# A change to a kernel

A Trainium2 kernel in raw Bass for eight cores. Each change is traced through the code before it is run; then its result is given, and at the end why.

## The inputs

From the reference program:

~~~python
D_MODEL = 1024
BATCH = 4
SEQ = 4096
DEPTH = 1
N_META = 16
CONV_WIDTH = D_MODEL
CONV_KERNEL = 31
POOL_WIDTH = D_MODEL
POOL_WINDOWS = (2, 4, 8, 16)
N_POOL_GROUPS = len(POOL_WINDOWS)
POOL_GROUP_DIM = POOL_WIDTH // N_POOL_GROUPS
N_BRANCHES = 2
D_FF = int(math.ceil(8 * D_MODEL / 3 / 256) * 256)
D_IN = 2 * CONV_WIDTH + POOL_WIDTH + N_BRANCHES * D_MODEL
RMS_EPS = 1e-6
LN_EPS = 1e-5
kernel_name = "hybrid_conv_pool_gated_encoder_block"
def setup_inputs(seed: int = 0) -> dict:
    key = jax.random.key(seed)
    ks = jax.random.split(key, 24)
    f32 = jnp.float32
    L, D = DEPTH, D_MODEL
    def nrm(k, shape, fan_in):
        return jax.random.normal(k, shape, f32) * (fan_in ** -0.5)
    def gain(k, shape):
        return 1.0 + 0.05 * jax.random.normal(k, shape, f32)
    return {
        "x": jax.random.normal(ks[0], (BATCH, SEQ, D), f32),
        "meta_tokens": jax.random.normal(ks[1], (N_META, D), f32),
        "g_mix": gain(ks[2], (L, D)),
        "w_in": nrm(ks[3], (L, D, D_IN), D),
        "b_gate": 0.02 * jax.random.normal(ks[4], (L, N_BRANCHES * D), f32),
        "w_dw": nrm(ks[5], (L, CONV_KERNEL, CONV_WIDTH), CONV_KERNEL),
        "b_dw": 0.02 * jax.random.normal(ks[6], (L, CONV_WIDTH), f32),
        "ln_g": gain(ks[7], (L, CONV_WIDTH)),
        "ln_b": 0.02 * jax.random.normal(ks[8], (L, CONV_WIDTH), f32),
        "w_conv_out": nrm(ks[9], (L, CONV_WIDTH, D), CONV_WIDTH),
        "w_pool": nrm(ks[10], (L, N_POOL_GROUPS, POOL_GROUP_DIM, POOL_GROUP_DIM), POOL_GROUP_DIM),
        "pool_scale": gain(ks[11], (L, POOL_WIDTH)),
        "w_pool_out": nrm(ks[12], (L, POOL_WIDTH, D), POOL_WIDTH),
        "w_o": nrm(ks[13], (L, D, D), D),
        "g_ffn": gain(ks[14], (L, D)),
        "w_ffn_gate": nrm(ks[15], (L, D, D_FF), D),
        "w_ffn_up": nrm(ks[16], (L, D, D_FF), D),
        "w_ffn_down": nrm(ks[17], (L, D_FF, D), D_FF),
        "g_final": gain(ks[18], (D,)),
    }
~~~

## The kernel

This version passes the check below. Parts that the changes do not touch are left out, as marked.

~~~python
import numpy as np
import ml_dtypes
import concourse.bass as bass
import concourse.mybir as mybir
from concourse.bass_utils import run_bass_kernel_spmd
F32 = mybir.dt.float32
BF16 = mybir.dt.bfloat16
ALU = mybir.AluOpType
AF = mybir.ActivationFunctionType
D = 1024
KC = 8
SEQ = 4096
BATCH = 4
NMETA = 16
DFF = 2816
NFC = DFF // 128
NCORES = 8
TOK = 2048
TT = 1024
NT = TOK // TT
NB = 2
HALO = 16
HALF = (TOK + 2 * HALO) // 2
HW = 528
XROWS = TOK + 2 * HALO
WINS = (2, 4, 8, 16)
RMS_EPS = 1e-6
LN_EPS = 1e-5
RING = 16
UNIT = 1024
REPN = 7 * HW + 524
ROWT = 104
NROW = XROWS // ROWT
BLK = 416
NBLK = XROWS // BLK
PC_BGA, PC_BGB, PC_LNG, PC_LNB, PC_PSC, PC_BDW, PC_EPS = 0, 8, 16, 32, 48, 56, 72
PC_COLS = 73
P1_STEPS = """
v3 v3 p6 v3 x2 v3 x2 v3 x2 k0
v4 x2 v4 x2 v4 p7 v4 x2 k1
v4 x2 v5 x2 v5 x2 v5 x2 p4 k2
v5 x2 v5 x2 v6 x4 p5 k3
v6 x2 v6 x2 v6 x2 v6 x2 k4
v7 v7 p2 x1 v7 x2 k5
v7 x2 v7 x1 k6
p3 x3 c7 x3 S1 e7 p0/ T p0/ S2 x2 S3 x2 n0 n1 p1 n2 n3 x4 M n4 n5 n6 n7
""".split()
NSG = 4
PE_VT = (6, 7)
def schedule():
    st = [("gain",), ("chain", 0, 0), ("chain", 0, 1), ("prod", 0, 0)]
    def row(n):
        if n + 2 < NROW:
            st.append(("chain", 0, n + 2))
        st.append(("ut", 0, n))
        if n + 1 < NROW:
            st.append(("prod", 0, n + 1))
    for n in range(4):
        row(n)
    for b in range(NBLK):
        for c, more in ((0, (4,)), (1, (5,)), (2, (6, 7))):
            st.append(("vg", 0, c, b))
            for d in more:
                if 4 * b + d < NROW:
                    row(4 * b + d)
    st += [("vgdone", 0, c) for c in range(3)] + [("upark", 0)]
    blocks, due = {}, []
    def pools(c, k):
        for _ in range(k):
            b = blocks[c] = blocks.get(c, -1) + 1
            st.append(("pool", 0, c, b))
        if b == NBLK - 1:
            due.extend(("pass", 0, c, half, j) for half in range(2) for j in range(c // 2 + 2))
    for s in P1_STEPS:
        k = int(s[1:2] or 0) if s not in ("T", "M") else 0
        if s[0] == "v":
            b = blocks[s] = blocks.get(s, -1) + 1
            st.append(("vg", 0, k, b))
            if b == NBLK - 1:
                st.append(("vgdone", 0, k))
        elif s[0] == "p":
            pools(k, NBLK if len(s) == 2 else 2 if k not in blocks else 3)
        elif s[0] == "x":
            st.extend(due[:k])
            del due[:k]
        elif s[0] == "k":
            st += [("conv", 0, k, 0), ("conv", 0, k, 1)]
        elif s == "M":
            st += [("merge", 0, g) for g in range(4)]
        else:
            st += [{"c": ("conv", 0, k, 0), "e": ("conv", 0, k, 1), "S": ("S%d" % k, 0), "T": ("stats", 0), "n": ("norm", 0, k)}[s[0]]]
    assert not due
    st.append(("S1", 1))
    pairs = [(c, b) for c in range(KC) for b in range(NB)]
    for i in range(NT):
        st += [("gates", i) + p for p in pairs[:NSG]]
        if i == 0:
            st += [("stats", 1), ("S2", 1), ("S3", 1), ("aload", 0, 0), ("aload", 0, 1), ("spark", 1)]
        st += [("po", i) + p for p in pairs[:2]]
        for n, p in enumerate(pairs):
            st.append(("co", i) + p)
            if n + NSG < 16:
                st.append(("gates", i) + pairs[n + NSG])
            if n + 2 < 16:
                st.append(("po", i) + pairs[n + 2])
            if n == 9:
                st += [("xres", i, t) for t in range(3)]
        for s in range(8):
            st.append(("wo", i, s))
            if s:
                st.append(("vchain", i, s - 1))
            if s:
                st.append(("vprod", i, s - 1))
        st += [("vchain", i, 7), ("wodone", i), ("ffn", i, 0, 0), ("ffn", i, 1, 0), ("vt", i, 6), ("vprod", i, 7), ("vt", i, 7),
               ("ffn", i, 0, 1), ("ffn", i, 1, 1)]
        nxt = i + 1 < NT
        if nxt:
            st += [("uload", i + 1), ("sload", 1), ("dload", 1, 0), ("dload", 1, 1)]
        for f in range(2, NFC):
            st += [("ffn", i, f, 0), ("ffn", i, f, 1)]
            if nxt and f % 2 == 1 and f < 19:
                c = (f - 3) // 2
                st.append(("norm", 1, c))
                if c + 2 < KC:
                    st.append(("dload", 1, c + 2))
# ... lines 126 to 130 left out
STEPS = schedule()
def units_of(st):
    k, a = st[0], st[1:]
    if k == "vg":
        return [f"gate{a[1]}", f"val{a[1]}"]
    if k == "co":
        return [f"co{a[1]}"]
    if k == "wo":
        return [f"wo{c}" for c in range(KC)]
    if k == "ffn":
        return [f"fg{a[1]}", f"fu{a[1]}"]
    if k == "down":
        return [f"fd{a[1]}_{t}" for t in range(NFC // 2)]
    names = {"pool": ("pool",), "conv": ("cw",), "gates": ("gA", "gB"), "merge": ("pw", "qw")}.get(k, ())
    return [f"{n}{a[1]}" for n in names]
# ... lines 146 to 172 left out
GROUPS = [g for st in STEPS for g in groups_of(st)]
G = {key: n for n, (key, _) in enumerate(GROUPS)}
ORD = {}
for _key, _stream in GROUPS:
    ORD[_key] = 1 + sum(s == _stream for _, s in GROUPS[:G[_key]])
SEQ_U = []
FREE = {}
# ... lines 180 to 186 left out
TAKE = {k: li for li, k in enumerate(SEQ_U)}
UNITS = list(dict.fromkeys(n for _, n in SEQ_U))
NU = len(UNITS)
SLOW = {(i, f"fd0_{t}"): (NFC // 2) * i + t + 1 for i in range(NT) for t in range(NFC // 2)}
LAST_USE = {}
for _n, _st in enumerate(STEPS):
    for _u in units_of(_st):
        LAST_USE[_st[1], _u] = _n
NORMS = []
SQUARES = []
# ... lines 197 to 208 left out
NI = {k: n for n, k in enumerate(NORMS)}
SI = {k: n for n, k in enumerate(SQUARES)}
VROWS = [k for k in NORMS if k[0] == "v"]
UB = {k: n % 3 for n, k in enumerate(VROWS)}
BY_PE = {k for k in VROWS if k[2] in PE_VT}
TR = {k: 16 * sum(x not in BY_PE and UB[x] == UB[k] for x in VROWS[:n + 1]) for n, k in enumerate(VROWS)}
VG = [st[1:] for st in STEPS if st[0] == "vg"]
POOLS = list(dict.fromkeys(st[2] for st in STEPS if st[0] == "pool"))
PO_N = {c: n for n, c in enumerate(POOLS)}
PASSES = {c: 2 * sum(x // 2 + 1 for x in POOLS[:n]) for n, c in enumerate(POOLS)}
AT = (0, 1, 2, 0, 1, 0, 1, 0)
AT_N = [sum(AT[x] == AT[c] for x in range(c + 1)) for c in range(KC)]
CV = [st[2:] for st in STEPS if st[0] == "conv"]
SUMS = [cv for cv in CV if cv[0]]
XUSES = (3, 3, 2)
def sg_before(a):
    n = VG.index(a)
    return max(0, n - 1)
def build_nc():
    nc = bass.Bass("TRN2", target_bir_lowering=False)
    xe = nc.dram_tensor("xe", [XROWS, D], F32, kind="ExternalInput")
    wst = nc.dram_tensor("wst", [NU, 128, UNIT], F32, kind="ExternalInput")
    wpt_d = nc.dram_tensor("wpt", [128, 4 * 512], F32, kind="ExternalInput")
    pc_d = nc.dram_tensor("pc", [128, PC_COLS], F32, kind="ExternalInput")
    gb_d = nc.dram_tensor("gb", [128, 3 * D], F32, kind="ExternalInput")
    id_d = nc.dram_tensor("ident", [128, 128], BF16, kind="ExternalInput")
    sel_d = nc.dram_tensor("sel", [128, 128], F32, kind="ExternalInput")
    ic_d = nc.dram_tensor("invc", [128, 32], F32, kind="ExternalInput")
    a_d = nc.dram_tensor("a_scr", [NT * KC, 2, 128, HW], BF16, kind="Internal")
    u_d = nc.dram_tensor("u_scr", [128, KC, NB, 512], BF16, kind="Internal")
    m_d = nc.dram_tensor("m_scr", [KC, 128, NB * 512], BF16, kind="Internal")
    n_d = nc.dram_tensor("n_scr", [NT * KC, 128, 1024], BF16, kind="Internal")
    c_d = nc.dram_tensor("c_scr", [KC, 128, 1024], F32, kind="Internal")
    s_d = nc.dram_tensor("s_scr", [2, 128, 512], F32, kind="Internal")
    gm_d = nc.dram_tensor("gm", [1, D], F32, kind="ExternalInput")
    out_d = nc.dram_tensor("out", [TOK, D], F32, kind="ExternalOutput")
    base0 = (nc.sbuf_base + 63) // 64 * 64
    top = nc.sbuf_top
    def alloc_at(name, shape, dt, off):
        return nc.alloc_sbuf_tensor_at(name, list(shape), dt, offset=off)
    class Area:
        def __init__(self, start, end):
            self.cur = start
            self.end = end
        def get(self, name, shape, dt):
            size = int(np.prod(shape[1:])) * mybir.dt.size(dt)
            off = self.cur
            self.cur += (size + 63) // 64 * 64
            assert self.cur <= self.end, (name, self.cur, self.end)
            return alloc_at(name, shape, dt, off)
        def hole(self, size):
            off = self.cur
            self.cur += size
            assert self.cur <= self.end, (size, self.cur, self.end)
            return Area(off, off + size)
# ... lines 264 to 271 left out
    stats = fix.get("stats", [128, len(NORMS), 4], F32)
# ... lines 273 to 291 left out
    x0 = [alloc_at(f"x0_{s}", [128, D], F32, r_d.cur + 4 * D * s) for s in range(8)]
# ... lines 293 to 298 left out
    rep = [r_rep.get(f"rep{i}", [128, 8 * HW], BF16) for i in range(2)]
# ... lines 300 to 320 left out
    sq = r_s.get("sq", [128, 2, 512], F32)
# ... lines 322 to 324 left out
    mean = r_n.get("mean", [128, 512], F32)
    rstd = r_n.get("rstd", [128, 512], F32)
# ... lines 327 to 334 left out
    psum = [nc.alloc_psum_tensor(f"ps{i}", [128, 512], F32) for i in range(8)]
    def bank(key):
        return psum[G[key] % 8]
    def sem(name):
        return nc.alloc_semaphore(name)
    s_mm, s_dt = sem("s_mm"), sem("s_dt")
    s_ev = {name: sem("s_" + name) for name in dict.fromkeys(x for _, x in GROUPS)}
    s_sq, s_me, s_rs, s_nrm = sem("s_sq"), sem("s_me"), sem("s_rs"), sem("s_nrm")
    s_cq, s_acc, s_sum = sem("s_cq"), sem("s_acc"), sem("s_sum")
    s_pass, s_edge, s_m2T, s_mB = (sem("s_" + x) for x in ("pass", "edge", "m2T", "mB"))
    s_const, s_wps = sem("s_const"), sem("s_wps")
    s_mean, s_root, s_rstd, s_sub, s_mul, s_swish = (sem("s_" + x) for x in ("mean", "root", "rstd", "sub", "mul", "swish"))
    s_mg = sem("s_mg")
    d_sp, d_sl = sem("d_sp"), sem("d_sl")
    d_cp = [sem(f"d_cp{i}") for i in range(2)]
    d_cl = [sem(f"d_cl{i}") for i in range(2)]
    d_gm = sem("d_gm")
# ... lines 352 to 356 left out
    d_x0 = [sem(f"d_x0{i}") for i in range(8)]
    d_out = [sem(f"d_out{i}") for i in range(8)]
    d_as = [[sem(f"d_as{i}{b}") for b in range(3)] for i in range(NT)]
    d_rep = [sem(f"d_rep{i}") for i in range(2)]
    d_n = [[sem(f"d_n{i}{c}") for c in range(KC)] for i in range(NT)]
    d_act = [sem(f"d_act{o}") for o in range(2)]
    d_up, d_ub, d_m2 = sem("d_up"), sem("d_ub"), sem("d_m2")
    d_mp = [sem(f"d_mp{i}") for i in range(2)]
    d_tr = [sem(f"d_tr{i}") for i in range(3)]
    def wt(i, name):
        return ring[TAKE[i, name] % RING]
    def pcc(col, c):
        return pc[:, col + c:col + c + 1]
    def conv_out(c, hf):
        return dB[c % 2] if hf else d_sb[:, c, :, :]
    def ln_in(i, c):
        return (lb[c % 2][:], lbh[c % 2][:]) if i else (d_sb[:, c, :, :], ash[:, c, :, :])
    def added(c, hf):
        return 2 * (SUMS.index((c, hf)) + 1)
    def stat(key):
        n = NI[key]
        return [stats[:, n, k:k + 1] for k in range(4)]
    def norm_rows(key):
        return ROWT if key[0] == "u" else 128
    def tensor_program(e):
        def begin(key):
            g = G[key]
            if g >= 8:
                before, stream = GROUPS[g - 8]
                e.wait_ge(s_ev[stream], ORD[before])
            return psum[g % 8]
        def have(i, name):
            li = TAKE[i, name]
            e.wait_ge(d_w[li % RING], 16 * (li // RING + 1))
            return ring[li % RING]
        def mm8(out, w, rhs_of):
            for k in range(KC):
                m = e.matmul(out, lhsT=w[:, k * 128:(k + 1) * 128], rhs=rhs_of(k), start=(k == 0), stop=(k == KC - 1))
            return m
        u2 = uT[:].rearrange("p k a m -> p k (a m)")
        for st in STEPS:
# ... lines 398 to 410 left out
            elif kind == "vg":
                c, b = st[2], st[3]
                e.wait_ge(s_ev["ut"], 4 * b + 4)
                for name in ("gate", "val"):
                    w = have(i, f"{name}{c}")
                    o = begin((name,) + st[1:])
                    mm8(o[:, 0:BLK], w, lambda k: u2[:, k, b * BLK:(b + 1) * BLK]).then_inc(s_mm, 1)
            elif kind == "gain":
                e.wait_ge(s_const, 2)
                e.wait_ge(d_gm, 16)
                for h in range(2):
# ... lines 422 to 425 left out
                w = have(i, f"pool{c}")
                o = begin(st)
                mm8(o[:, 0:BLK], w, lambda k: u2[:, k, b * BLK:(b + 1) * BLK]).then_inc(s_mm, 1)
            elif kind == "conv":
                c, n = st[2], st[3]
                w = have(i, f"cw{c}")
                e.wait_ge(d_rep[n], 32 * (c + 1))
                for r in range(2):
                    o = begin(("conv", i, c, n, r))
                    for q in range(4):
                        for j in range(4):
                            g = 4 * r + j
                            m = e.matmul(o[32 * j:32 * j + 32, :], lhsT=w[:, (4 * g + q) * 32:(4 * g + q) * 32 + 32],
# ... lines 439 to 509 left out
            elif kind == "down":
                h, q = st[2], st[3]
                if h == 0:
                    e.wait_ge(s_ev["fT"], ORD["fu", i, NFC - 1, q])
                tiles = range(4 * q, 4 * q + 4)
                def part(s, o, t):
                    w = have(i, f"fd{h}_{t}") if q == 0 and s == 0 else wt(i, f"fd{h}_{t}")
                    for j in range(2):
                        m = e.matmul(o[:], lhsT=fT[:, 2 * t + j, s * 128:(s + 1) * 128], rhs=w[:, j * 512:(j + 1) * 512],
                                     start=(t == 0 and j == 0), stop=(t == NFC // 2 - 1 and j == 1))
                    return m
# ... lines 521 to 535 left out
    def scalar_program(e):
        def square(key, src, n, acc, scratch):
            if SI[key] > 0:
                e.wait_ge(s_sq, SI[key])
            e.activation(out=scratch, in_=src, func=AF.Square, scale=1.0 / 32.0, accum_out=acc[0:n, :]).then_inc(s_sq, 1)
        for st in STEPS:
            kind, i = st[0], st[1] if len(st) > 1 else 0
            if kind == "gain":
                for h in range(2):
                    e.wait_ge(s_mm, G["gain", h] + 1)
                    e.activation(out=gb[:, 0, h * 512:(h + 1) * 512], in_=bank(("gain", h))[:], func=AF.Copy).then_inc(s_ev["gain"], 1)
            elif kind == "chain":
                idx = st[2]
                e.wait_ge(d_x0[idx % 8], 16 * (idx // 8 + 1))
                square(("u", i, idx), x0[idx % 8][0:ROWT, :], ROWT, stat(("u", i, idx))[0], sqj0[0:ROWT, :])
            elif kind == "upark":
                e.wait_ge(d_wpt, 16)
                e.wait_ge(d_pc, 16)
                for g in range(4):
                    for ee in range(2):
                        x = e.activation(out=wps[:, g, ee * 256:ee * 256 + 256], in_=wpt[:, g, ee * 256:ee * 256 + 256],
                                         func=AF.Copy, scale=pcc(PC_PSC, 2 * g + ee))
                    x.then_inc(s_wps, 1)
                e.activation(out=hbg[:], in_=pc[:, PC_BGA:PC_BGA + 16], func=AF.Copy, scale=0.5).then_inc(s_wps, 1)
            elif kind == "vchain":
                s = st[2]
                e.wait_ge(s_ev["wo"], ORD["wo", i, s, 1])
                square(("v", i, s), h1[s][:], 128, stat(("v", i, s))[0], sqj[:])
            elif kind in ("ut", "vt"):
# ... lines 565 to 568 left out
                src3 = bank(st).bitcast(BF16)[:].rearrange("p (k c) -> p k c", k=KC)[:, :, 0:n]
                e.activation(out=dst[:, :, c0:c0 + n], in_=src3, func=AF.Copy).then_inc(s_ev[kind], 1)
            elif kind == "vg":
                key = ("gate",) + st[1:]
# ... lines 573 to 575 left out
                e.activation(out=sg[VG.index(st[1:]) % 2][:], in_=bank(key)[:, 0:BLK], func=AF.Tanh,
                             scale=0.5).then_inc(s_ev["sg"], 1)
            elif kind == "pool":
                c, b = st[2], st[3]
# ... lines 580 to 583 left out
                e.wait_ge(s_mm, G[st] + 1)
                e.activation(out=p2[:, b * BLK:(b + 1) * BLK], in_=bank(st)[:, 0:BLK], func=AF.Copy).then_inc(s_ev["psb"], 1)
            elif kind == "conv":
                c, hf = st[2], st[3]
# ... lines 588 to 593 left out
                for r in range(2):
                    key = ("conv", i, c, hf, r)
                    e.wait_ge(s_mm, G[key] + 1)
                    e.activation(out=conv_out(c, hf)[:, r, :], in_=bank(key)[:], func=AF.Identity, bias=pcc(PC_BDW, 2 * c + r),
                                 scale=0.5).then_inc(s_ev["dv"], 1)
                if c == 0:
                    dst = acc_qB if hf else acc_q
# ... lines 601 to 604 left out
                e.wait_ge(s_ev["dv"], ORD["conv", i, c, hf, 1])
                e.activation(out=dst[:], in_=conv_out(c, hf)[:] if hf else conv_out(c, hf), func=AF.Square).then_inc(s_cq, 1)
            elif kind == "merge":
                g = st[2]
                for k2 in range(2):
                    for h in range(2):
                        key = ("merge", i, g, k2, h)
                        e.wait_ge(s_mm, G[key] + 1)
                        e.activation(out=wm[:, 2 * g + k2, h * 512:(h + 1) * 512], in_=bank(key)[:],
                                     func=AF.Copy).then_inc(s_ev["wm"], 1)
            elif kind == "stats":
                key = ("st", i, 0)
                e.wait_ge(s_acc, added(KC - 1, i))
                if i:
                    e.wait_ge(s_mul, KC)
                e.wait_ge(s_mm, G[key] + 1)
                e.activation(out=mean[:], in_=bank(key)[:], func=AF.Copy, scale=1.0 / D).then_inc(s_mean, 1)
                e.activation(out=rstd[:], in_=bank(key)[:], func=AF.Square, scale=1.0 / D).then_inc(s_ev["msq"], 1)
            elif kind == "S2":
                e.wait_ge(s_ev["var"], i + 1)
                e.activation(out=rstd[:], in_=rstd[:], func=AF.Sqrt, bias=pcc(PC_EPS, 0), scale=1.0).then_inc(s_root, 1)
            elif kind == "norm":
                c = st[2]
                e.wait_ge(s_mul, KC * i + c + 1)
                src, dst = ln_in(i, c)
                for r in range(2):
                    e.activation(out=dst[:, r, 0:512], in_=src[:, r, :], func=AF.Silu, bias=pcc(PC_LNB, 2 * c + r),
                                 scale=pcc(PC_LNG, 2 * c + r)).then_inc(s_swish, 1)
            elif kind == "gates":
                c, b = st[2], st[3]
                n = 2 * c + b
                if n == 0:
                    e.wait_ge(s_wps, 5)
                    if i == 0:
                        e.wait_ge(s_ev["aT"], len(VG))
                        for half in range(2):
                            for k in range(2):
                                e.wait_ge(d_as[half][k], 16 * AT.count(k))
                        for k in range(2):
                            e.wait_ge(d_mp[k], 64)
                    else:
                        e.wait_ge(s_ev["fT"], ORD["fu", i - 1, NFC - 1, 1])
                if n >= NSG:
                    e.wait_ge(s_mg, 16 * i + n - NSG + 1)
                for ab in range(2):
                    key = ("g",) + st[1:] + (ab,)
                    e.wait_ge(s_mm, G[key] + 1)
                    e.activation(out=(sgA, sgB)[ab][n % NSG][:], in_=bank(key)[:], func=AF.Tanh,
                                 bias=hbg[:, 8 * ab + c:8 * ab + c + 1], scale=0.5).then_inc(s_ev["gt"], 1)
            elif kind == "ffn":
                key = ("fg",) + st[1:]
# ... lines 656 to 658 left out
                e.wait_ge(s_mm, G[key] + 1)
                e.activation(out=sgf[(n - 1) % 3][:], in_=bank(key)[:], func=AF.Silu).then_inc(s_ev["sgf"], 1)
            elif kind == "down":
                h, q = st[2], st[3]
# ... lines 663 to 665 left out
    def vector_program(e):
        def mean_eps(key):
            n = norm_rows(key)
            ms, rs, me, _ = stat(key)
            e.wait_ge(s_sq, SI[key] + 1)
            e.tensor_scalar(out=me[0:n, :], in0=ms[0:n, :], scalar1=RMS_EPS, scalar2=None, op0=ALU.add).then_inc(s_me, 1)
        def product(key, src, dst, n, g_ap):
            rs = stat(key)[1]
            e.wait_ge(s_rs, NI[key] + 1)
            return e.scalar_tensor_tensor(out=dst, in0=src, scalar=rs[0:n, :], in1=g_ap, op0=ALU.mult, op1=ALU.mult)
        for st in STEPS:
# ... lines 677 to 679 left out
            elif kind == "prod":
                idx = st[2]
                if idx == 0:
                    e.wait_ge(s_ev["gain"], 2)
                e.wait_ge(d_x0[idx % 8], 16 * (idx // 8 + 1))
                if idx >= 4:
                    e.wait_ge(s_mm, G["ut", 0, idx - 4] + 1)
                product(("u", i, idx), x0[idx % 8][0:ROWT, :], ub0[idx % 4][0:ROWT, :], ROWT, gb[0:ROWT, 0, :]).then_inc(s_nrm, 1)
            elif kind == "vchain":
                mean_eps(("v", i, st[2]))
# ... lines 690 to 725 left out
            elif kind == "pass":
# ... lines 727 to 755 left out
                else:
# ... lines 757 to 762 left out
                    if n >= 2:
                        e.wait_ge(d_mp[n % 2], 16 * (n // 2))
                    e.scalar_tensor_tensor(out=mb[n % 2][:], in0=sums, scalar=1.0 / w, in1=psb[:, :, 520:1032],
                                           op0=ALU.mult, op1=ALU.subtract).then_inc(s_edge, 1)
# ... lines 767 to 774 left out
                e.wait_ge(s_acc, added(KC - 1, i))
                for acc in (acc_sB, acc_qB) if i else (acc_s, acc_q):
                    e.tensor_tensor(out=acc[:, 0, :], in0=acc[:, 0, :], in1=acc[:, 1, :], op=ALU.add).then_inc(s_sum, 1)
            elif kind == "S2":
                e.wait_ge(s_ev["msq"], i + 1)
                e.wait_ge(s_mm, G["st", i, 1] + 1)
                e.scalar_tensor_tensor(out=rstd[:], in0=bank(("st", i, 1))[:], scalar=1.0 / D, in1=rstd[:],
                                       op0=ALU.mult, op1=ALU.subtract).then_inc(s_ev["var"], 1)
            elif kind == "S3":
                e.wait_ge(s_root, i + 1)
                e.reciprocal(out=rstd[:], in_=rstd[:]).then_inc(s_rstd, 1)
            elif kind == "norm":
                c = st[2]
                n = KC * i + c + 1
                mn, rs = (meanB, rstdB) if i else (mean, rstd)
                if i:
                    if c == 0:
                        e.wait_ge(d_sl, 32)
                    e.wait_ge(d_cl[c % 2], 16 * (c // 2 + 1))
                elif c == 0:
                    e.wait_ge(s_mean, 1)
                    e.wait_ge(s_rstd, 1)
                    e.wait_ge(s_cq, CV.index((KC - 1, 0)) + 1)
                t = ln_in(i, c)[0]
                e.tensor_tensor(out=t, in0=t, in1=mn[:].unsqueeze(1).to_broadcast([128, 2, 512]), op=ALU.subtract).then_inc(s_sub, 1)
                e.wait_ge(s_sub, n)
                e.tensor_tensor(out=t, in0=t, in1=rs[:].unsqueeze(1).to_broadcast([128, 2, 512]), op=ALU.mult).then_inc(s_mul, 1)
            elif kind == "po":
                n = 2 * st[2] + st[3]
                t = sgB[n % NSG][:]
                e.wait_ge(s_ev["gt"], ORD[("g",) + st[1:] + (1,)])
                e.wait_ge(s_mm, G[st] + 1)
                e.scalar_tensor_tensor(out=t, in0=t, scalar=1.0, in1=bank(st)[:], op0=ALU.add, op1=ALU.mult).then_inc(s_ev["po"], 1)
            elif kind == "co":
                c, b = st[2], st[3]
# ... lines 810 to 813 left out
                e.scalar_tensor_tensor(out=ta, in0=ta, scalar=1.0, in1=bank(st)[:], op0=ALU.add,
                                       op1=ALU.mult).then_inc(s_ev["co"], 1)
                e.wait_ge(s_ev["po"], ORD[("po",) + st[1:]])
                e.wait_ge(s_ev["co"], ORD[st])
                e.tensor_tensor(out=mT[i][:, c, b * 512:(b + 1) * 512], in0=ta, in1=tb, op=ALU.add).then_inc(s_mg, 1)
# ... lines 819 to 829 left out
                    e.wait_ge(s_mm, G[key] + 1)
                    e.scalar_tensor_tensor(out=h1[s][:, hs], in0=bank(key)[:], scalar=0.5, in1=xt[i][s % 3][:, hs],
                                           op0=ALU.mult, op1=ALU.add).then_inc(s_ev["wo"], 1)
            elif kind == "ffn":
                f, b = st[2], st[3]
                key = ("fu",) + st[1:]
                e.wait_ge(s_ev["sgf"], ORD[("fg",) + st[1:]])
                e.wait_ge(s_mm, G[key] + 1)
                e.tensor_tensor(out=fT[:, f, b * 512:(b + 1) * 512], in0=bank(key)[:], in1=sgf[(ORD[key] - 1) % 3][:],
                                op=ALU.mult).then_inc(s_ev["fT"], 1)
            elif kind == "down":
                h, q = st[2], st[3]
                tiles = range(4 * q, 4 * q + 4)
                def add(s):
                    ho = h1[s][:, h * 512:(h + 1) * 512]
                    key = ("down", i, h, s)
                    if h == 0:
                        e.wait_ge(s_sq, SI["v", i, s] + 1)
                        e.wait_ge(s_nrm, NI["v", i, s] + 1)
                    e.wait_ge(s_mm, G[key] + 1)
                    e.tensor_tensor(out=ho, in0=bank(key)[:], in1=ho, op=ALU.add).then_inc(s_ev["dn"], 1)
                def both(s):
                    ms, _, me, mt = stat(("f", i, s))
                    e.wait_ge(s_sq, SI["f", i, s, 1] + 1)
                    e.scalar_tensor_tensor(out=me, in0=ms, scalar=RMS_EPS, in1=mt, op0=ALU.add, op1=ALU.add).then_inc(s_me, 1)
                def last(s):
                    if i == 0 and s == 0:
                        e.wait_ge(d_gb[2], 16)
                    for p in range(2):
                        ho = h1[s][:, p * 512:(p + 1) * 512]
                        x = product(("f", i, s), ho, ho, 128, gb[:, 0, p * 512:(p + 1) * 512])
                        x.then_inc(s_nrm if p else s_fp, 1)
# ... lines 862 to 876 left out
    def gpsimd_program(e):
        todo = [0]
        def weights(k):
            for li in range(todo[0], min(todo[0] + k, len(SEQ_U))):
                if li >= RING:
                    before = SEQ_U[li - RING]
                    if before in SLOW and not before[1].endswith(f"_{NFC // 2 - 1}"):
                        e.wait_ge(s_dt, SLOW[before] - before[0])
                    else:
                        e.wait_ge(s_mm, FREE[before])
                e.dma_start(out=ring[li % RING][:], in_=wst.ap()[UNITS.index(SEQ_U[li][1])]).then_inc(d_w[li % RING], 16)
            todo[0] = min(todo[0] + k, len(SEQ_U))
        def power(key):
            n = norm_rows(key)
            _, rs, me, _ = stat(key)
            e.wait_ge(s_me, NI[key] + 1)
            e.tensor_tensor(out=rs[0:n, :], in0=me[0:n, :], in1=nhalf[0:n, 0:1], op=ALU.pow).then_inc(s_rs, 1)
        e.memset(ones[:], 1.0).then_inc(s_const, 1)
        e.memset(nhalf[:], -0.5).then_inc(s_const, 1)
        weights(2)
        e.wait_ge(s_const, 2)
        for n, st in enumerate(STEPS):
            kind, i = st[0], st[1] if len(st) > 1 else 0
            if kind == "chain":
                power(("u", i, st[2]))
                if st[2] in (0, 2, 6, 9, 12, 15, 18):
                    weights(2)
            elif kind == "vchain":
                power(("v", i, st[2]))
            elif kind == "down" and st[2] == 1:
                for s in range(4 * st[3], 4 * st[3] + 4):
                    power(("f", i, s))
            weights(sum(LAST_USE[st[1], u] == n for u in units_of(st)))
    def sync_program(e):
        def x_load(idx):
            if idx >= 8:
                e.wait_ge(s_nrm, NI["u", 0, idx - 8] + 1)
            if idx >= 4:
                e.wait_ge(d_x0[(idx - 4) % 8], 16 * ((idx - 4) // 8 + 1))
            r = ROWT * idx
            src = bass.AP(xe, (r // HALF + 2 * (r % HALF)) * D, [[2 * D, ROWT], [1, D]])
            e.dma_start(out=x0[idx % 8][0:ROWT, :], in_=src).then_inc(d_x0[idx % 8], 16)
        def res_load(i, s):
            if s >= 3:
                e.wait_ge(s_ev["wo"], ORD["wo", i, s - 3, 1])
            elif i:
                e.wait_ge(s_mm, G["down", i - 1, 1, 7] + 1)
            else:
                e.wait_ge(s_ev["var"], NT)
            r0 = i * TT + HALO + s // 4 + 256 * (s % 4)
            e.dma_start(out=xt[i][s % 3][:], in_=bass.AP(xe, r0 * D, [[2 * D, 128], [1, D]])).then_inc(d_xt[s % 3], 16)
        def store_a(c):
            e.wait_ge(s_ev["aT"], max(ORD["val", 0, c, b] for b in range(NBLK)))
            for half in range(2):
                e.dma_start(out=a_d.ap()[KC * half + c].rearrange("a p m -> p a m"),
                            in_=aT[AT[c]][:, :, 512 * half:512 * half + HW]).then_inc(d_as[half][AT[c]], 16)
        def load_rep(c, hf):
            if c:
                e.wait_ge(s_mm, G["conv", 0, c - 1, hf, 1] + 1)
            e.wait_ge(d_as[hf][AT[c]], 16 * AT_N[c])
            for a in range(2):
                src = bass.AP(a_d, ((KC * hf + c) * 2 + a) * 128 * HW + 1 - a, [[8 * HW, 16], [1, 4], [1, REPN]])
                e.dma_start(out=rep[hf][64 * a:64 * a + 64, 0:REPN], in_=src).then_inc(d_rep[hf], 16)
        e.dma_start(out=grow[:], in_=gm_d.ap()).then_inc(d_gm, 16)
        x_load(0)
        e.dma_start(out=ident[:], in_=id_d.ap()).then_inc(d_id, 16)
        for idx in range(1, NROW):
            x_load(idx)
        e.dma_start(out=pc[:], in_=pc_d.ap()).then_inc(d_pc, 16)
        e.dma_start(out=wpt[:], in_=wpt_d.ap().rearrange("p (g c) -> p g c", g=4)).then_inc(d_wpt, 16)
        e.dma_start(out=sel[:], in_=sel_d.ap()).then_inc(d_sel, 16)
        e.dma_start(out=invc[:], in_=ic_d.ap().rearrange("p (g o c) -> p g o c", g=4, o=2)).then_inc(d_ic, 16)
        for st in STEPS:
            kind, i = st[0], st[1] if len(st) > 1 else 0
# ... lines 951 to 955 left out
            elif kind == "upark":
                e.wait_ge(s_ev["ut"], NROW)
                e.dma_start(out=u_d.ap(), in_=uT[:, :, :, 520:1032]).then_inc(d_up, 16)
            elif kind == "conv":
                c, hf = st[2], st[3]
                if c + 1 < KC:
                    load_rep(c + 1, hf)
                if hf:
                    e.wait_ge(s_ev["dv"], ORD["conv", i, c, hf, 1])
                    e.dma_start(out=c_d.ap()[c].rearrange("p (r m) -> p r m", r=2), in_=dB[c % 2][:]).then_inc(d_cp[c % 2], 16)
            elif kind == "pass" and st[3] == 1 and st[4] == st[2] // 2 + 1:
                n = PO_N[st[2]]
                e.wait_ge(s_mB, n + 1)
                e.dma_start(out=m_d.ap()[st[2]], in_=mb[n % 2][:].rearrange("p o m -> p (o m)")).then_inc(d_mp[n % 2], 16)
            elif kind == "norm":
                c = st[2]
                e.wait_ge(s_swish, 2 * (KC * i + c + 1))
                e.dma_start(out=n_d.ap()[KC * i + c].rearrange("p (r m) -> p r m", r=2),
                            in_=ln_in(i, c)[1][:, :, 0:512]).then_inc(d_n[i][c], 16)
            elif kind == "spark":
                e.wait_ge(s_mean, 2)
                e.dma_start(out=s_d.ap()[0], in_=mean[:]).then_inc(d_sp, 16)
                e.wait_ge(s_rstd, 2)
                e.dma_start(out=s_d.ap()[1], in_=rstd[:]).then_inc(d_sp, 16)
                for k in (1, 2):
                    e.dma_start(out=gb[:, k % 2, :], in_=gb_d.ap()[:, k * D:(k + 1) * D]).then_inc(d_gb[k], 16)
            elif kind == "sload":
                e.wait_ge(s_ev["wo"], ORD["wo", 0, 7, 1])
                e.wait_ge(d_sp, 32)
                e.dma_start(out=meanB[:], in_=s_d.ap()[0]).then_inc(d_sl, 16)
                e.dma_start(out=rstdB[:], in_=s_d.ap()[1]).then_inc(d_sl, 16)
            elif kind == "dload":
                c = st[2]
                if c >= 2:
                    e.wait_ge(d_n[1][c - 2], 16)
                else:
                    e.wait_ge(d_cp[c], 64)
                e.dma_start(out=lb[c % 2][:], in_=c_d.ap()[c].rearrange("p (r m) -> p r m", r=2)).then_inc(d_cl[c % 2], 16)
            elif kind == "aload":
                o = st[2]
# ... lines 996 to 1001 left out
                for c in range(KC):
                    e.wait_ge(d_n[i][c], 16)
                    src = bass.AP(n_d, (KC * i + c) * 131072 + 16384 * o, [[512, 32], [32768, 4], [1, 512]])
                    e.dma_start(out=actT[i][:, c, o, :], in_=src).then_inc(d_act[o], 16)
            elif kind == "uload":
                e.wait_ge(s_mm, G["wo", i - 1, 7, 1] + 1)
                e.wait_ge(d_up, 16)
                e.dma_start(out=uB[:], in_=u_d.ap()).then_inc(d_ub, 16)
            elif kind == "mload":
                e.wait_ge(s_mm, G["fu", i - 1, NFC - 1, 1] + 1)
                for k in range(2):
                    e.wait_ge(d_mp[k], 64)
                e.dma_start(out=m2T[:].rearrange("p c o m -> p c (o m)"), in_=m_d.ap().rearrange("c p n -> p c n")).then_inc(d_m2, 16)
            elif kind == "xres":
                res_load(i, st[2])
# ... lines 1017 to 1030 left out
        for s in range(8):
            e.wait_ge(d_out[s], 32 * NT)
    with nc.Block() as block:
        block.tensor(tensor_program)
# ... lines 1035 to 1039 left out
def _weight_units(inputs):
    f32 = np.float32
    def sl(w, c0):
        return np.asarray(w, f32)[0][:, c0:c0 + 128].reshape(KC, 128, 128).transpose(1, 0, 2).reshape(128, UNIT)
# ... lines 1044 to 1046 left out
    wst = np.zeros((NU, 128, UNIT), f32)
    for n, name in enumerate(UNITS):
        key = name.rstrip("0123456789")
# ... lines 1050 to 1054 left out
        idx = int(name[len(key):])
        if key in ("pw", "qw"):
# ... lines 1057 to 1060 left out
        elif key == "cw":
# ... lines 1062 to 1066 left out
                    for q in range(4):
                        for o in range(2):
                            k = 2 * (4 * q + sh) + (2 - a) - o - 1
                            if 0 <= k < 31:
                                for g in range(8):
                                    m[a, ch, sh, g, q, o, ch] = taps[k, :, g]
            wst[n] = m.reshape(128, UNIT)
        else:
            w, c0 = where[key]
            wst[n] = sl(inputs[w], c0 + 128 * idx)
    return wst
def _host_inputs(inputs):
    f32 = np.float32
    x = np.asarray(inputs["x"], f32)
    meta = np.asarray(inputs["meta_tokens"], f32)
    def fm(v):
        return np.ascontiguousarray(np.asarray(v, f32).reshape(KC, 128).T)
# ... lines 1084 to 1100 left out
    T = SEQ + NMETA
    shared = {"wst": _weight_units(inputs), "gm": np.ascontiguousarray(gb[0:1, 0:D]), "pc": pc, "gb": gb, "ident": ident, "sel": sel.reshape(128, 128),
              "wpt": np.ascontiguousarray(wpt)}
    maps = []
    for core in range(NCORES):
        b, half = core // 2, core % 2
        xe = np.zeros((XROWS, D), f32)
# ... lines 1108 to 1125 left out
_NC_CACHE = {}
def kernel(**inputs):
    maps = _host_inputs(inputs)
    if "nc" not in _NC_CACHE:
        _NC_CACHE["nc"] = build_nc()
    nc = _NC_CACHE["nc"]
    res = run_bass_kernel_spmd(nc, maps, core_ids=list(range(NCORES)))
    out = np.empty((BATCH, SEQ, D), np.float32)
    for core in range(NCORES):
        b, half = core // 2, core % 2
        out[b, half * TOK:(half + 1) * TOK] = res.results[core]["out"]
    return out
~~~

## The check

Each version is built for the chip and then run in the instruction-level simulator with its race detector on. The run must end, and the outputs must be finite and agree with the reference within bounds. A version can fail by a data race, a semaphore race, a deadlock, NaN or inf, wrong values, a read of memory that it has not written, or a refusal by the build. The simulator fills memory that was never written with NaN and refuses most reads of bytes that still belong to an earlier tile. The race detector takes semaphore waits and drains, with what follows from them, as order. Queue order serves between TensorE's matmuls and transposes, except in the row-tile case below; on another engine it does not order a compute instruction's write after an earlier compute instruction's read, whatever the distance. It also counts as data races, when nothing orders them, two engines on one PSUM bank and 32-partition quadrant, reads included; two matmuls from different row tiles of one tiling mode into one bank and quadrant; and two Pool instructions in which different Q7 cores both read or both write the same 16 partitions, the cores being counted from each operand's start partition. A wait on an engine's compute instruction covers its earlier compute instructions. Most reads of SBUF or PSUM bytes last written under another tensor's name are refused, padding included.

## Change 1, to the kernel above

~~~diff
--- before.py
+++ after.py
@@ -36,34 +36,38 @@
 PC_BGA, PC_BGB, PC_LNG, PC_LNB, PC_PSC, PC_BDW, PC_EPS = 0, 8, 16, 32, 48, 56, 72
 PC_COLS = 73
 P1_STEPS = """
-v3 v3 p6 v3 x2 v3 x2 v3 x2 k0
-v4 x2 v4 x2 v4 p7 v4 x2 k1
-v4 x2 v5 x2 v5 x2 v5 x2 p4 k2
-v5 x2 v5 x2 v6 x4 p5 k3
-v6 x2 v6 x2 v6 x2 v6 x2 k4
-v7 v7 p2 x1 v7 x2 k5
-v7 x2 v7 x1 k6
-p3 x3 c7 x3 S1 e7 p0/ T p0/ S2 x2 S3 x2 n0 n1 p1 n2 n3 x4 M n4 n5 n6 n7
+v3 v3 y p6 v3 x2 v3 x2 v3 x2 k0
+v4 x2 v4 x2 y v4 p7 v4 x2 k1
+v4 x2 v5 x2 y v5 x2 v5 x2 p4 k2
+v5 x2 v5 x2 y v6 x4 p5 k3
+v6 x2 v6 x2 y v6 x2 v6 x2 k4
+v7 v7 p2 x1 y v7 x2 k5
+v7 x2 y v7 x1 k6
+p3 y x3 c7 S1 x3 e7 p0/ T p0/ Z1 S2 S3 Z Z2 n0 n1 M n2 n3 x4 g0 g1 g2 n4 n5 p1 n6 n7 Z3 x4
 """.split()
 NSG = 4
 PE_VT = (6, 7)
 def schedule():
-    st = [("gain",), ("chain", 0, 0), ("chain", 0, 1), ("prod", 0, 0)]
+    st = [("gain",), ("chain", 0, 0), ("chain", 0, 1), ("chain", 0, 2), ("prod", 0, 0), ("prod", 0, 1)]
     def row(n):
+        if n + 3 < NROW:
+            st.append(("chain", 0, n + 3))
+        st.append(("ut", 0, n))
         if n + 2 < NROW:
-            st.append(("chain", 0, n + 2))
-        st.append(("ut", 0, n))
-        if n + 1 < NROW:
-            st.append(("prod", 0, n + 1))
+            st.append(("prod", 0, n + 2))
     for n in range(4):
         row(n)
     for b in range(NBLK):
-        for c, more in ((0, (4,)), (1, (5,)), (2, (6, 7))):
+        for c, more in ((0, (4, 5)), (1, (6, 7)), (2, ())):
             st.append(("vg", 0, c, b))
+            if b == NBLK - 1:
+                st.append(("vgdone", 0, c))
             for d in more:
                 if 4 * b + d < NROW:
                     row(4 * b + d)
-    st += [("vgdone", 0, c) for c in range(3)] + [("upark", 0)]
+    st.append(("maps", 0))
+    pairs = [(c, b) for c in range(KC) for b in range(NB)]
+    copies = [(c, hf) for c in range(KC) for hf in range(2)]
     blocks, due = {}, []
     def pools(c, k):
         for _ in range(k):
@@ -72,7 +76,7 @@
         if b == NBLK - 1:
             due.extend(("pass", 0, c, half, j) for half in range(2) for j in range(c // 2 + 2))
     for s in P1_STEPS:
-        k = int(s[1:2] or 0) if s not in ("T", "M") else 0
+        k = int(s[1:2] or 0)
         if s[0] == "v":
             b = blocks[s] = blocks.get(s, -1) + 1
             st.append(("vg", 0, k, b))
@@ -83,26 +87,29 @@
         elif s[0] == "x":
             st.extend(due[:k])
             del due[:k]
+        elif s == "y":
+            st += [("copy", 0) + copies.pop(0) for _ in range(2)]
+        elif s[0] == "Z":
+            st.append((f"S{k}" if k else "stats", 1))
+        elif s[0] == "g":
+            st.append(("gates", 0) + pairs[k])
         elif s[0] == "k":
             st += [("conv", 0, k, 0), ("conv", 0, k, 1)]
         elif s == "M":
             st += [("merge", 0, g) for g in range(4)]
         else:
             st += [{"c": ("conv", 0, k, 0), "e": ("conv", 0, k, 1), "S": ("S%d" % k, 0), "T": ("stats", 0), "n": ("norm", 0, k)}[s[0]]]
-    assert not due
-    st.append(("S1", 1))
-    pairs = [(c, b) for c in range(KC) for b in range(NB)]
+    assert not due and not copies
     for i in range(NT):
-        st += [("gates", i) + p for p in pairs[:NSG]]
+        st += [("gates", i) + p for p in pairs[(0 if i else 3):NSG]]
         if i == 0:
-            st += [("stats", 1), ("S2", 1), ("S3", 1), ("aload", 0, 0), ("aload", 0, 1), ("spark", 1)]
-        st += [("po", i) + p for p in pairs[:2]]
+            st += [("aload", 0, 0), ("aload", 0, 1), ("spark", 1), ("upark", 0)]
+        st += [("po", i) + p for p in pairs[:NSG]]
         for n, p in enumerate(pairs):
             st.append(("co", i) + p)
             if n + NSG < 16:
                 st.append(("gates", i) + pairs[n + NSG])
-            if n + 2 < 16:
-                st.append(("po", i) + pairs[n + 2])
+                st.append(("po", i) + pairs[n + NSG])
             if n == 9:
                 st += [("xres", i, t) for t in range(3)]
         for s in range(8):
@@ -111,12 +118,12 @@
                 st.append(("vchain", i, s - 1))
             if s:
                 st.append(("vprod", i, s - 1))
-        st += [("vchain", i, 7), ("wodone", i), ("ffn", i, 0, 0), ("ffn", i, 1, 0), ("vt", i, 6), ("vprod", i, 7), ("vt", i, 7),
-               ("ffn", i, 0, 1), ("ffn", i, 1, 1)]
+        st += [("vchain", i, 7), ("vprod", i, 7), ("wodone", i), ("ffn", i, 0, 0), ("vt", i, 6), ("ffn", i, 1, 0), ("vt", i, 7),
+               ("ffn", i, 2, 0), ("ffn", i, 0, 1), ("ffn", i, 1, 1), ("ffn", i, 2, 1)]
         nxt = i + 1 < NT
         if nxt:
             st += [("uload", i + 1), ("sload", 1), ("dload", 1, 0), ("dload", 1, 1)]
-        for f in range(2, NFC):
+        for f in range(3, NFC):
             st += [("ffn", i, f, 0), ("ffn", i, f, 1)]
             if nxt and f % 2 == 1 and f < 19:
                 c = (f - 3) // 2
@@ -342,6 +349,7 @@
     s_sq, s_me, s_rs, s_nrm = sem("s_sq"), sem("s_me"), sem("s_rs"), sem("s_nrm")
     s_cq, s_acc, s_sum = sem("s_cq"), sem("s_acc"), sem("s_sum")
     s_pass, s_edge, s_m2T, s_mB = (sem("s_" + x) for x in ("pass", "edge", "m2T", "mB"))
+    s_cpy = sem("s_cpy")
     s_const, s_wps = sem("s_const"), sem("s_wps")
     s_mean, s_root, s_rstd, s_sub, s_mul, s_swish = (sem("s_" + x) for x in ("mean", "root", "rstd", "sub", "mul", "swish"))
     s_mg = sem("s_mg")
@@ -429,7 +437,7 @@
             elif kind == "conv":
                 c, n = st[2], st[3]
                 w = have(i, f"cw{c}")
-                e.wait_ge(d_rep[n], 32 * (c + 1))
+                e.wait_ge(s_cpy, CV.index((c, n)) + 1)
                 for r in range(2):
                     o = begin(("conv", i, c, n, r))
                     for q in range(4):
@@ -548,7 +556,7 @@
                 idx = st[2]
                 e.wait_ge(d_x0[idx % 8], 16 * (idx // 8 + 1))
                 square(("u", i, idx), x0[idx % 8][0:ROWT, :], ROWT, stat(("u", i, idx))[0], sqj0[0:ROWT, :])
-            elif kind == "upark":
+            elif kind == "maps":
                 e.wait_ge(d_wpt, 16)
                 e.wait_ge(d_pc, 16)
                 for g in range(4):
@@ -615,14 +623,14 @@
             elif kind == "stats":
                 key = ("st", i, 0)
                 e.wait_ge(s_acc, added(KC - 1, i))
-                if i:
-                    e.wait_ge(s_mul, KC)
                 e.wait_ge(s_mm, G[key] + 1)
-                e.activation(out=mean[:], in_=bank(key)[:], func=AF.Copy, scale=1.0 / D).then_inc(s_mean, 1)
-                e.activation(out=rstd[:], in_=bank(key)[:], func=AF.Square, scale=1.0 / D).then_inc(s_ev["msq"], 1)
+                mn, rs = (sq[:, 0, :], sq[:, 1, :]) if i else (mean[:], rstd[:])
+                e.activation(out=mn, in_=bank(key)[:], func=AF.Copy, scale=1.0 / D).then_inc(s_mean, 1)
+                e.activation(out=rs, in_=bank(key)[:], func=AF.Square, scale=1.0 / D).then_inc(s_ev["msq"], 1)
             elif kind == "S2":
                 e.wait_ge(s_ev["var"], i + 1)
-                e.activation(out=rstd[:], in_=rstd[:], func=AF.Sqrt, bias=pcc(PC_EPS, 0), scale=1.0).then_inc(s_root, 1)
+                rs = sq[:, 1, :] if i else rstd[:]
+                e.activation(out=rs, in_=rs, func=AF.Sqrt, bias=pcc(PC_EPS, 0), scale=1.0).then_inc(s_root, 1)
             elif kind == "norm":
                 c = st[2]
                 e.wait_ge(s_mul, KC * i + c + 1)
@@ -640,10 +648,10 @@
                         for half in range(2):
                             for k in range(2):
                                 e.wait_ge(d_as[half][k], 16 * AT.count(k))
-                        for k in range(2):
-                            e.wait_ge(d_mp[k], 64)
                     else:
                         e.wait_ge(s_ev["fT"], ORD["fu", i - 1, NFC - 1, 1])
+                if i == 0 and n in (2, 3):
+                    e.wait_ge(d_mp[n - 2], 64)
                 if n >= NSG:
                     e.wait_ge(s_mg, 16 * i + n - NSG + 1)
                 for ab in range(2):
@@ -778,11 +786,13 @@
             elif kind == "S2":
                 e.wait_ge(s_ev["msq"], i + 1)
                 e.wait_ge(s_mm, G["st", i, 1] + 1)
-                e.scalar_tensor_tensor(out=rstd[:], in0=bank(("st", i, 1))[:], scalar=1.0 / D, in1=rstd[:],
+                rs = sq[:, 1, :] if i else rstd[:]
+                e.scalar_tensor_tensor(out=rs, in0=bank(("st", i, 1))[:], scalar=1.0 / D, in1=rs,
                                        op0=ALU.mult, op1=ALU.subtract).then_inc(s_ev["var"], 1)
             elif kind == "S3":
                 e.wait_ge(s_root, i + 1)
-                e.reciprocal(out=rstd[:], in_=rstd[:]).then_inc(s_rstd, 1)
+                rs = sq[:, 1, :] if i else rstd[:]
+                e.reciprocal(out=rs, in_=rs).then_inc(s_rstd, 1)
             elif kind == "norm":
                 c = st[2]
                 n = KC * i + c + 1
@@ -833,6 +843,8 @@
             elif kind == "ffn":
                 f, b = st[2], st[3]
                 key = ("fu",) + st[1:]
+                if i == 0 and f == 0 and b == 0:
+                    e.wait_ge(d_up, 16)
                 e.wait_ge(s_ev["sgf"], ORD[("fg",) + st[1:]])
                 e.wait_ge(s_mm, G[key] + 1)
                 e.tensor_tensor(out=fT[:, f, b * 512:(b + 1) * 512], in0=bank(key)[:], in1=sgf[(ORD[key] - 1) % 3][:],
@@ -893,20 +905,26 @@
             e.tensor_tensor(out=rs[0:n, :], in0=me[0:n, :], in1=nhalf[0:n, 0:1], op=ALU.pow).then_inc(s_rs, 1)
         e.memset(ones[:], 1.0).then_inc(s_const, 1)
         e.memset(nhalf[:], -0.5).then_inc(s_const, 1)
+        e.wait_ge(s_const, 2)
+        e.wait_ge(d_x0[1], 16)
         weights(2)
-        e.wait_ge(s_const, 2)
         for n, st in enumerate(STEPS):
             kind, i = st[0], st[1] if len(st) > 1 else 0
             if kind == "chain":
                 power(("u", i, st[2]))
-                if st[2] in (0, 2, 6, 9, 12, 15, 18):
+                if st[2] in (1, 3, 6, 8, 10, 12, 14):
                     weights(2)
+            elif kind == "copy":
+                c, hf = st[2], st[3]
+                e.wait_ge(d_rep[hf], 32 * (c + 1))
+                e.tensor_copy(out=rep[hf][64:128, 0:REPN], in_=rep[hf][0:64, 2:REPN + 2]).then_inc(s_cpy, 1)
             elif kind == "vchain":
                 power(("v", i, st[2]))
             elif kind == "down" and st[2] == 1:
                 for s in range(4 * st[3], 4 * st[3] + 4):
                     power(("f", i, s))
-            weights(sum(LAST_USE[st[1], u] == n for u in units_of(st)))
+            while RING <= todo[0] < len(SEQ_U) and LAST_USE[SEQ_U[todo[0] - RING]] <= n:
+                weights(1)
     def sync_program(e):
         def x_load(idx):
             if idx >= 8:
@@ -914,15 +932,16 @@
             if idx >= 4:
                 e.wait_ge(d_x0[(idx - 4) % 8], 16 * ((idx - 4) // 8 + 1))
             r = ROWT * idx
-            src = bass.AP(xe, (r // HALF + 2 * (r % HALF)) * D, [[2 * D, ROWT], [1, D]])
-            e.dma_start(out=x0[idx % 8][0:ROWT, :], in_=src).then_inc(d_x0[idx % 8], 16)
+            src = bass.AP(xe, (r // HALF + 2 * (r % HALF)) * D, [[2 * D, ROWT], [512, 2], [1, 512]])
+            dst = x0[idx % 8][0:ROWT, :].rearrange("p (h n) -> p h n", h=2)
+            e.dma_start(out=dst, in_=src).then_inc(d_x0[idx % 8], 16)
         def res_load(i, s):
             if s >= 3:
                 e.wait_ge(s_ev["wo"], ORD["wo", i, s - 3, 1])
             elif i:
                 e.wait_ge(s_mm, G["down", i - 1, 1, 7] + 1)
             else:
-                e.wait_ge(s_ev["var"], NT)
+                e.wait_ge(d_sp, 32)
             r0 = i * TT + HALO + s // 4 + 256 * (s % 4)
             e.dma_start(out=xt[i][s % 3][:], in_=bass.AP(xe, r0 * D, [[2 * D, 128], [1, D]])).then_inc(d_xt[s % 3], 16)
         def store_a(c):
@@ -935,8 +954,8 @@
                 e.wait_ge(s_mm, G["conv", 0, c - 1, hf, 1] + 1)
             e.wait_ge(d_as[hf][AT[c]], 16 * AT_N[c])
             for a in range(2):
-                src = bass.AP(a_d, ((KC * hf + c) * 2 + a) * 128 * HW + 1 - a, [[8 * HW, 16], [1, 4], [1, REPN]])
-                e.dma_start(out=rep[hf][64 * a:64 * a + 64, 0:REPN], in_=src).then_inc(d_rep[hf], 16)
+                src = bass.AP(a_d, ((KC * hf + c) * 2 + a) * 128 * HW + 1 - a, [[1, 2], [8 * HW, 16], [1, REPN + 2]])
+                e.dma_start(out=rep[hf][32 * a:32 * a + 32, 0:REPN + 2], in_=src).then_inc(d_rep[hf], 16)
         e.dma_start(out=grow[:], in_=gm_d.ap()).then_inc(d_gm, 16)
         x_load(0)
         e.dma_start(out=ident[:], in_=id_d.ap()).then_inc(d_id, 16)
@@ -974,9 +993,9 @@
                             in_=ln_in(i, c)[1][:, :, 0:512]).then_inc(d_n[i][c], 16)
             elif kind == "spark":
                 e.wait_ge(s_mean, 2)
-                e.dma_start(out=s_d.ap()[0], in_=mean[:]).then_inc(d_sp, 16)
+                e.dma_start(out=s_d.ap()[0], in_=sq[:, 0, :]).then_inc(d_sp, 16)
                 e.wait_ge(s_rstd, 2)
-                e.dma_start(out=s_d.ap()[1], in_=rstd[:]).then_inc(d_sp, 16)
+                e.dma_start(out=s_d.ap()[1], in_=sq[:, 1, :]).then_inc(d_sp, 16)
                 for k in (1, 2):
                     e.dma_start(out=gb[:, k % 2, :], in_=gb_d.ap()[:, k * D:(k + 1) * D]).then_inc(d_gb[k], 16)
             elif kind == "sload":
@@ -1070,7 +1089,7 @@
                             if 0 <= k < 31:
                                 for g in range(8):
                                     m[a, ch, sh, g, q, o, ch] = taps[k, :, g]
-            wst[n] = m.reshape(128, UNIT)
+            wst[n] = m.reshape(2, 16, 2, 2, UNIT).transpose(2, 0, 3, 1, 4).reshape(128, UNIT)
         else:
             w, c0 = where[key]
             wst[n] = sl(inputs[w], c0 + 128 * idx)
~~~

### Trace

**Step 1. Hunks in order.**
- P1_STEPS and `schedule()`: new tokens `y` (two copies), `Z`/`Z1`/`Z2`/`Z3` (stats, S1, S2, S3 of half 1), `g0..g2` (gates early). Chains run three rows ahead; `vgdone` is per column; `maps` splits from `upark`, which moves behind `spark`; `po` runs NSG ahead; `vprod 7` precedes `wodone`; ffn 0..2 are interleaved.
- Semaphore `s_cpy` is added. PE conv waits on it instead of `d_rep`.
- Scalar: `maps`; stats and S2 of half 1 use `sq`; the `s_mul` wait goes; gates' `d_mp` waits move to n = 2, 3.
- Vector: S2 and S3 of half 1 in `sq`; first ffn waits `d_up`.
- Pool: start waits, weight counts, `copy`, new refill loop.
- Sync: `x_load` as [104, 2, 512]; `res_load` waits `d_sp`; `load_rep` fills 64 partitions; `spark` stores `sq`.
- Host: `cw` rows permuted.

**Step 2. Does the token list parse and balance?** `int(s[1:2] or 0)` gives 0 for T, M, y, Z. There are eight `y`, hence 16 copies. Each of v3..v7 occurs five times. Passes due per pool are 2·(c//2+2): 10, 10, 8, 8, 6, 6, 4, 4, which is 56. The x tokens give 6+6+8+8+8+3+3, then 3+3+4+4: also 56. Line 2 spends c6's tenth pass before `p7`, and line 3 ends at 20 with c6 and c7 finished. The assertion holds.

**Step 3. Do rep's rows match the weights?** New source is `[[1, 2], [8 * HW, 16], [1, REPN + 2]]`, so partition 32a + 16s + ch holds shift s. The copy moves columns 2.. to partitions 64.., giving shift 2 + s at 64 + 32a + 16s + ch. The host reshapes (a, ch, sh) to (a, ch, h, s) with sh = 2h + s, and transposes to (h, a, s, ch). Row = 64h + 32a + 16s + ch; they agree. Width: REPN + 2 = 7·528 + 526 = 4222, within 4224. The last source index inside a channel group for a = 0, s = 1 is 1 + 1 + 4221 = 4223, also within 4224. The copy reads columns 2..4221, all DMA-written under the name rep.

**Step 4. Is the copy ordered?** Pool waits `d_rep[hf]` ≥ 32(c+1), both DMAs, then increments `s_cpy`. Copy order (0,0), (0,1), (1,0)... equals CV order, since k gives both halves and c7 precedes e7. So PE's `CV.index((c, n)) + 1` is the right count. `load_rep(c+1, hf)` waits for conv (c, hf, 1) on `s_mm`; that matmul followed copy c. Hence the next DMA cannot overtake copy c's read, nor can copy c+1's write overtake conv c. A middle trip, c = 3, hf = 1: Pool waits 128, s_cpy becomes 8, PE waits CV.index + 1 = 8. Last trip, c = 7: 256 and 16.

**Step 5. Can different Q7 cores collide?** The copy's cores 0-3 read 0..63 and write 64..127, while `power` on 128 rows uses cores 4-7 for 64..127. The Trainium skill's GPSIMD page says consecutive Pool instructions are no barrier between cores. The u powers: vg's last block waits `s_ev["ut"]` ≥ 20, which needs every product and so every power; store_a, `d_as`, `d_rep` and the copy's wait follow. The v powers wait `s_me`, which depends on conv results and thus on the copies. Copies use one core mapping among themselves. The operands are SBUF with starts 0 and 64. Closed.

**Step 6. Could Pool, PE and sync deadlock?** Load counts: 2 at start and 2 after each of seven chains, 16 = RING. By `vg 0 0 0`, chains 0..6 have passed, so eight units are issued and six are needed for c = 0..2. After that li loads when unit li−16 has its last use. By use order (the ordering code is partly left out): gate6, 18, follows gate1, 2; cw5, 26, follows gate4, 10; pool0, 30, follows gate5, 14; gA0, 39, follows gate7, 23, done before k6; co0, 44, follows pool3, 28. All are loaded before use, and Pool blocked at copy (1,0) waits on conv 0 and the column stores before it, whose units are among the first 16. Head-of-line blocking for fg0..fg2, held longer, concerns fg8 onward only.

The initial `d_x0[1]` ≥ 16 wait cannot be confused with load 9, which waits for product 1 and hence Pool's later power.

**Step 7. Is `sq` free and intact for half 1?** Scalar waits `s_acc` ≥ added(7, 1), after every conv sum, so vector's reads are finished. Then the Square, `msq`, vector subtract, `var`, Sqrt, `s_root`, reciprocal, `s_rstd` form one chain. Vector Z2 precedes n0, and Z3 follows n7; each waits on a scalar step already passed. `spark` waits `s_mean` 2 and `s_rstd` 2, then stores. Mean and rstd stay untouched while norms 0..7 read them, so dropping the `s_mul` wait loses nothing there.

The old `res_load` wait on `var` also implied `s_mul` ≥ 8. The new `d_sp` ≥ 32 implies `s_rstd` 2, issued on vector after n7, and a wait on an engine's compute instruction covers its earlier compute instructions. Ordering is kept.

**Step 8. Early gates.** g2 waits `d_mp[0]` ≥ 64, pools 6, 4, 2, 0; c0's four passes (`x4`) stand before g0, and sync's store comes before n4. Gate 3 waits `d_mp[1]`, pools 7, 5, 3, 1; c1's passes stand before it. No cycle. Whether slots 0 and 1 of sgA/sgB overlap pass scratch depends on addresses left out; the split waits fit slots 2 and 3 over mb[0] and mb[1]. This stays unseen.

**Step 9. Banks in the new gate rhythm.** gates 0..3 take 8 groups, po 0..3 four. Then each trip up to n = 11 is co, gA, gB, po: four groups, so a bank returns after two trips. For n = 2 to 11, co_n waits for co_{n−2}, gates n+4 for gates n+2. Scalar gates n+4 wait `s_mg` for co n, which PE issued earlier, and vector po n+4 follows co n. Gate slot n mod 4 is free by that same wait. No cycle.

**Step 10. The late upark.** uT is read by DMA after `spark`; the first fT write waits `d_up` on vector, which covers later fT writes. Gates of half 0 only read uT. If another tensor overlapped uT before ffn it would race, but the layout lines are left out.

**Step 11. Tail order.** ffn b = 0 covers rows 0..3, so vt 6 and 7 between b = 0 tiles are needed only by b = 1, issued after. In half 0 vprod 7 writes slot 7 % 3 = 1, last used by row 4, not by row 6. prod idx ≥ 4 waits ut idx−4, which precedes it. x_load's two 512 runs name the same 1024 columns.

**Step 12. Weighing.** No printed line yields a certain fault. The riskiest access is the Pool copy into rep's upper 64 partitions, closed by PE's `s_cpy` wait and `load_rep`'s `s_mm` wait. The remaining risk is overlap in hidden layout for `sq`, the early gate slots and uT, which would appear as a data race. The forecast is a pass.

Verdict before the run: it passes the check (chance of passing: 75 in 100).

### Result

The version passed the check.

## Why change 1 passed

A near version deadlocked:

~~~text
DeadlockException: Deadlock detected!
simulate(): machine quiescent with 5 timeline(s) still parked — deadlock:
  Core 0: PE waits for PL, PL waits for PE.
  Core 0: PE is stuck at I-1764 (EventSemaphore, just before kernel.py:446): s_cpy (Sem130) is 10 and must be >= 11. PL I-9293 (TensorCopy, kernel.py:920) would add 1, but comes 3 instructions after I-9290, where PL is stuck; 5 more instructions would add to it.
  Core 0: PL is stuck at I-9290 (EventSemaphore, just before kernel.py:899): s_mm (Sem100) is 143 and must be >= 151. PE I-1781 (Matmult, kernel.py:446) would add 1, but comes 17 instructions after I-1764, where PE is stuck; 422 more instructions would add to it.
[cut]
~~~

From that version to this one:

~~~diff
--- before.py
+++ after.py
@@ -649,8 +649,8 @@
                             for k in range(2):
                                 e.wait_ge(d_as[half][k], 16 * AT.count(k))
-                        for k in range(2):
-                            e.wait_ge(d_mp[k], 64)
                     else:
                         e.wait_ge(s_ev["fT"], ORD["fu", i - 1, NFC - 1, 1])
+                if i == 0 and n in (2, 3):
+                    e.wait_ge(d_mp[n - 2], 64)
                 if n >= NSG:
                     e.wait_ge(s_mg, 16 * i + n - NSG + 1)
@@ -924,5 +924,6 @@
                 for s in range(4 * st[3], 4 * st[3] + 4):
                     power(("f", i, s))
-            weights(sum(LAST_USE[st[1], u] == n for u in units_of(st)))
+            while RING <= todo[0] < len(SEQ_U) and LAST_USE[SEQ_U[todo[0] - RING]] <= n:
+                weights(1)
     def sync_program(e):
         def x_load(idx):
~~~

The riskiest place is Pool's queue, which now carries `tensor_copy` between weight loads. A load waits on PE (`s_mm`), and PE's `conv` waits on the copies (`s_cpy`). The order holds because `LAST_USE[SEQ_U[todo[0] - RING]] <= n` lets Pool issue a load only when the unit it overwrites has its last use at or before the present step. So Pool never waits there for later PE work.

The near version issued one load per unit freed at step n, whichever slot came next. In line six, `p2` stands before `y`, and `v7` runs on into line seven. Counted in order of first use (the code that builds `SEQ_U` is partly left out), pool2 is the 24th unit freed, so its load is number 39, over number 23, likely gate7, still needed after `k5`.

The message fits. Pool waits for `s_mm` 151 at 143, three instructions before the copy, and `s_cpy` 10 must reach 11, which is conv (5, 0). Counting one increment per group, four conv groups and four `v7` groups make the missing eight. This is a rule of the code: two in-order queues must not each wait for work that stands behind the other's wait. The `d_mp` lines do not enter this cycle; they remove a later one, since at `g0` Scalar would wait for pool 1's store (`d_mp[1]` at 64) while its own `p1` steps stand behind `g2`.

On a chip. No chip run of this version is shown, and a pass in the simulator leaves that open.

The trace in hindsight. The forecast was right. Step 6 decided it: it reads the refill as "li loads when unit li−16 has its last use" and places gA0 (39) after gate7 (23), the slot pair that the near version likely stuck on. It did not single out `p2` before `y`, and step 12 named the copy's write as the riskiest access instead. Recounted: 56 passes, 16 copies, width 4222 of 4224, `d_rep` 256, `d_mp` 64. Steps 6, 8, 9, 10 and 11 partly rested on left-out ordering, grouping and layout; the pass settles the doubts on `sq`, the early gate slots and uT for the checker.

To carry over. When compute that another engine waits for is added to an in-order queue that also issues ring refills, check for each refill ahead of it that the use it waits for comes no later in the step order. Counting freed units is not enough where units are freed out of ring order.
